# A change to a kernel

A Trainium2 kernel in raw Bass. Each change is traced through the code before it is run; then its result is given, and at the end why.

## The inputs

From the reference program:

~~~python
D_MODEL = 1024
BATCH = 1
SEQ = 512
DEPTH = 1
HEAD_DIM = 64
PLE_DIM = 256
RMS_EPS = 1e-6
DIL_HEADS = 8
DIL_PATTERNS = ((128, 1), (512, 4), (2048, 16))
DIL_BLOCK = 128
NSA_HEADS = 8
NSA_KV_HEADS = 2
CMP_BLOCK = 32
CMP_STRIDE = 16
CMP_HIDDEN = 256
SLC_BLOCK = 64
SLC_TOP_N = 16
SLC_FORCE = 1e9
WIN_SIZE = 512
WIN_BLOCK = 128
NSA_Q_CHUNK = 64
N_EXPERTS = 64
TOP_K = 8
N_GROUPS = 8
TOP_GROUPS = 4
EXPERT_HIDDEN = 256
SHARED_HIDDEN = 256
ROUTED_SCALE = 2.5
MOE_BLOCK = 256
A_WIDTH = DIL_HEADS * HEAD_DIM
B_WIDTH = NSA_HEADS * HEAD_DIM
KV_WIDTH = NSA_KV_HEADS * HEAD_DIM
IN_SIZES = (A_WIDTH, A_WIDTH, A_WIDTH, B_WIDTH, KV_WIDTH, KV_WIDTH, KV_WIDTH, KV_WIDTH, KV_WIDTH, KV_WIDTH, 3 * NSA_HEADS, D_MODEL, D_MODEL)
IN_COLS = sum(IN_SIZES)
kernel_name = "hybrid_dilated_nsa_moe_block"
~~~

The reference program's inputs, by name, type and shape:

~~~text
x: float32 [1, 512, 1024]
p: float32 [1, 1, 512, 256]
g_mix: float32 [1, 1024]
w_in: float32 [1, 1024, 4888]
cmp_pos_k: float32 [1, 32, 64]
cmp_w1_k: float32 [1, 2048, 256]
cmp_b1_k: float32 [1, 256]
cmp_w2_k: float32 [1, 256, 64]
cmp_pos_v: float32 [1, 32, 64]
cmp_w1_v: float32 [1, 2048, 256]
cmp_b1_v: float32 [1, 256]
cmp_w2_v: float32 [1, 256, 64]
w_branch_a: float32 [1, 512, 1024]
w_branch_b: float32 [1, 512, 1024]
w_out: float32 [1, 1024, 1024]
g_ffn: float32 [1, 1024]
w_router: float32 [1, 1024, 64]
router_bias: float32 [1, 64]
w_gate: float32 [1, 64, 1024, 256]
w_up: float32 [1, 64, 1024, 256]
w_down: float32 [1, 64, 256, 1024]
ws_gate: float32 [1, 1024, 256]
ws_up: float32 [1, 1024, 256]
ws_down: float32 [1, 256, 1024]
g_ple: float32 [1, 1024]
w_ple_gate: float32 [1, 1024, 1024]
w_ple: float32 [1, 256, 1024]
g_final: float32 [1024]
~~~

## The kernel

This version passes the check below. Parts that the changes do not touch are left out, as marked.

~~~python
from contextlib import ExitStack
import numpy as np
import concourse.bass as bass
from concourse import mybir
F32 = mybir.dt.float32
I32 = mybir.dt.int32
ALU = mybir.AluOpType
ACT = mybir.ActivationFunctionType
AX_X = mybir.AxisListType.X
P = 128
S = 512
D = 1024
NT = S // P
KD = D // P
DH = 64
NH = 8
PLE = 256
EPS = 1e-6
BIG = 1e30
WIDTH_A = NH * DH
COL_QA, COL_KA, COL_VA, COL_QB = 0, WIDTH_A, 2 * WIDTH_A, 3 * WIDTH_A
COL_KCR = 4 * WIDTH_A
COL_VCR, COL_KS, COL_VS, COL_KW, COL_VW, COL_GN = (COL_KCR + 128 * i for i in range(1, 7))
COL_GA = COL_GN + 3 * NH
COL_GB = COL_GA + D
CMP_STRIDE, CMP_BLOCK = 16, 32
NC = S // CMP_STRIDE - 1
NE = 64
NG = 8
EH = 256
CAP = 128
ROUTED_SCALE = 2.5
NOV = (S * 8 - NE) // CAP
NPAD = 2
# ... lines 35 to 74 left out
def build(nc, a, dbg=None):
# ... lines 76 to 78 left out
    xn2_d = nc.dram_tensor("xn2_rows", (S, D), F32, kind="Internal").ap()
    rows_d = nc.dram_tensor("expert_rows", (S * 8, D), F32, kind="Internal").ap()
    ctx = ExitStack()
    with ctx:
        def sb(name, shape, dt=F32):
            return ctx.enter_context(nc.sbuf_tensor("sb_" + name, shape, dt))
        def ps(name, shape, dt=F32):
            return ctx.enter_context(nc.psum_tensor(name, shape, dt))
        def sem(name):
            return ctx.enter_context(nc.semaphore(name))
        cst = sb("cst", [P, ncst])
        C = {k: cst[:, o:o + n] for k, (o, n) in place.items()}
        ident = C["ident"]
        h = sb("h", [P, NT, D])
        xnT = sb("xnT", [P, KD, S])
        y = sb("y", [P, NT, D])
        gateT = sb("gateT", [P, 2 * KD, S])
        r1 = sb("r1", [P, 6144])
        r2 = sb("r2", [P, 8192])
        r3 = sb("r3", [P, 8192])
        work = sb("work", [P, 7152])
        small = sb("small", [P, 448])
        bank = [ps(f"bank{i}", [P, 512]) for i in range(8)]
        def psv(i, *shape):
            n = int(np.prod(shape))
            v = bank[i][:, 0:n]
            if len(shape) == 2:
                return v.rearrange("p (a b) -> p a b", a=shape[0])
            return v
        def chunks(ap):
            return ap.rearrange("(k p) n -> p k n", p=P)
# ... lines 110 to 118 left out
        ms, rr = small[:, 96:100], small[:, 100:104]
        def load_norm_gain(eng, dst, src, s):
            eng.dma_start(dst, src.partition_broadcast(P)).then_inc(s, 16)
# ... lines 122 to 127 left out
            def _(sp):
                for t in range(NT):
                    sp.dma_start(h[:, t, :], a["x"][0, t * P:(t + 1) * P, :]).then_inc(s_x[t], 16)
                sp.dma_start(cst[:, :], a["cst"]).then_inc(s_cst, 16)
                sp.dma_start(gn_w, w_in[:, :, COL_GN:COL_GN + 24]).then_inc(s_gn, 16)
                for i, col in enumerate((COL_QA, COL_KA, COL_VA)):
                    sp.dma_start(wA[:, i], w_in[:, :, col:col + P]).then_inc(s_wA[i], 16)
                sp.dma_start(wfA, w_in[:, :, COL_GA:COL_GA + 256]).then_inc(s_wf, 16)
            @block.gpsimd
            def _(pool):
                load_norm_gain(pool, gbc, a["g_mix"][0], s_g)
                pool.wait_ge(s_cst, 16)
                for t in range(NT):
                    pool.wait_ge(s_ms, t + 1)
                    nc.gpsimd.tensor_tensor(rr[:, t:t + 1], ms[:, t:t + 1], C["nhalf"][:, 0:1], ALU.pow).then_inc(s_rr, 1)
            @block.vector
            def _(dve):
                for t in range(NT):
                    dve.wait_ge(s_x[t], 16)
                    norm_sums(dve, t, h[:, t, :], y[:, t, :], ms).then_inc(s_ms, 1)
                dve.wait_ge(s_g, 16)
                for t in range(NT):
                    dve.wait_ge(s_rr, t + 1)
                    nc.vector.scalar_tensor_tensor(out=y[:, t, :], in0=h[:, t, :], scalar=rr[:, t:t + 1], in1=gbc,
                                                   op0=ALU.mult, op1=ALU.mult).then_inc(s_xn, 1)
                for k in range(0, KD, 2):
                    dve.wait_ge(s_tp, k + 1)
                    nc.vector.tensor_copy(xnT[:, k, :], bank[k][:, :]).then_inc(s_tc, 1)
# ... lines 156 to 172 left out
            def _(act):
                for k in range(1, KD, 2):
                    act.wait_ge(s_tp, k + 1)
                    nc.scalar.copy(xnT[:, k, :], bank[k][:, :]).then_inc(s_ng, 1)
                act.wait_ge(s_nsa, 1)
                nc.scalar.activation(gates, psv(0, NT, 24), ACT.Sigmoid)
# ... lines 179 to 206 left out
        A = {n: sem("a_" + n) for n in names.split()}
        B = {n: sem("b_" + n) for n in names.split()}
# ... lines 209 to 215 left out
        BS, BT, BV, BJ, BF = (0, 1), 2, (3, 4), (5, 6), 7
# ... lines 217 to 386 left out
            def _(act):
                with act.Fori(0, 4) as it:
                    attend_act(act, unitsA, it, A, lambda u, w: rowsum[:, w:w + 1])
# ... lines 390 to 395 left out
            def _(sp):
                sp.wait_ge(B["projected"], 9)
                load_b_group(sp, w_in, wBk, wBq, wBv, 1, s_wB)
                sp.wait_ge(B["f_done"], 4)
                sp.dma_start(wfB, w_in[:, :, COL_GB + 512:COL_GB + 1024]).then_inc(s_wfB, 16)
                sp.wait_ge(B["projected"], 18)
                sp.dma_start(wo, chunks(a["w_out"][0])).then_inc(s_wo, 16)
                for i, n in enumerate("ab"):
                    sp.dma_start(wm[:, i], a["w_branch_" + n][0].rearrange("(k p) n -> p k n", p=P)).then_inc(s_wm, 16)
# ... lines 405 to 503 left out
            def _(act):
                with act.Fori(0, 2) as it:
                    for i in range(2):
                        act.wait_ge(s_hid, 2 * it + i + 1)
                        for c in range(2):
                            nc.scalar.activation(hTc[:, i, c, 0:NC], bank[BJ[1 - i]][:, c * 32:c * 32 + NC], ACT.Gelu_apprx_tanh,
                                                 bias=b1c[:, 2 * i + c:2 * i + c + 1]).then_inc(s_gelu, 1)
                    attend_act(act, unitsB, it, B, lambda u, w: rsum3[:, u["group"] % 2, u["br"]:u["br"] + 1])
        if "yb" in dbg:
            dump(nc, sem("d3"), dbg["yb"], y[:, :, 512:1024])
        mT = xnT
        yT = r1[:, 0:4096].rearrange("p (k n) -> p k n", k=KD)
        wsg = r1[:, 0:4096].rearrange("p (i k n) -> p i k n", i=2, k=KD)
        wsd = r1[:, 4096:6144].rearrange("p (c n) -> p c n", c=2)
        xn2T = gateT[:, 0:KD, :]
        wr = gateT[:, KD, 0:512].rearrange("p (k n) -> p k n", k=KD)
        rb = gateT[:, KD + 1, 0:NE]
        gbc2 = gateT[:, KD + 2:KD + 4, :].rearrange("p a b -> p (a b)")
        xpart = small[:, 96:104]
        NEP = NE + NPAD
        at = [0]
        def wk(n, *dims):
            v = work[:, at[0]:at[0] + n]
            at[0] += n
            if len(dims) == 2:
                return v.rearrange("p (a b) -> p a b", a=dims[0])
            if len(dims) == 3:
                return v.rearrange("p (a b c) -> p a b c", a=dims[0], b=dims[1])
            return v
        posm = wk(NEP * NT, NEP, NT)
        tokw = wk(NEP * NT * 3, NEP, NT, 3)
        wts = wk(NEP)
        dstf = wk(NEP)
        didx = wk(2).bitcast(I32)
        etab = wk(NOV).bitcast(I32)
        ntot = wk(1).bitcast(I32)
        q128 = wk(NOV)
        idx = wk(2).bitcast(I32)
        onehot = wk(NT * CAP, NT, CAP)
        xgT = wk(KD * CAP, KD, CAP)
        sg, hid = wk(EH), wk(EH)
        hT = wk(2 * CAP, 2, CAP)
        at_moe = at[0]
# ... lines 547 to 559 left out
        shid = y
        cn = "yt_done yt_dve yt_act sig merged_pe merged wo_done h_done ms rr xn stored xt_done xt_dve xt_act r_done sco mask pos_pe posd cnt_pe nov ov_pe gu_done silu hid hT_pe hT dn_done dn_out".split()
        M = {n: sem("m_" + n) for n in cn}
        s_ws, s_wr, s_g2, s_W = sem("s_ws"), sem("s_wr"), sem("s_g2"), [[sem(f"s_Wgu{b}"), sem(f"s_Wd{b}")] for b in range(2)]
        W = [r3[:, 0:6144], r2[:, 0:6144]]
        Wgu = [w[:, 0:4096].rearrange("p (i k n) -> p i k n", i=2, k=KD) for w in W]
        Wd = [w[:, 4096:6144].rearrange("p (c n) -> p c n", c=2) for w in W]
        xg = [r3[:, 6144 + b * D:6144 + (b + 1) * D] for b in range(2)]
        osb = [r2[:, 6144 + b * D:6144 + (b + 1) * D] for b in range(2)]
        def by_expert(name, par):
            if name == "w_down":
                v = a[name][0].rearrange("(e b) (p c) n -> e b p c n", b=2, c=2)
            else:
                v = a[name][0].rearrange("(e b) (p k) n -> e b p k n", b=2, k=KD)
            return v[:, par]
        def load_gu(sp, e2, par):
            for i, n in enumerate(("w_gate", "w_up")):
                sp.dma_start(Wgu[par][:, i], by_expert(n, par)[e2]).then_inc(s_W[par][0], 16)
        def load_d(sp, e2, par):
            sp.dma_start(Wd[par], by_expert("w_down", par)[e2]).then_inc(s_W[par][1], 16)
        with nc.Block() as block:
            @block.sync
            def _(sp):
                sp.wait_ge(M["merged"], KD)
                sp.dma_start(wr, chunks(a["w_router"][0])).then_inc(s_wr, 16)
                sp.dma_start(rb, a["router_bias"][0].partition_broadcast(P)).then_inc(s_wr, 16)
                sp.dma_start(gbc2, a["g_ffn"][0].partition_broadcast(P)).then_inc(s_g2, 16)
                for i, n in enumerate(("ws_gate", "ws_up")):
                    sp.dma_start(wsg[:, i], chunks(a[n][0])).then_inc(s_ws, 16)
                sp.dma_start(wsd, a["ws_down"][0].rearrange("(c p) n -> p c n", p=P)).then_inc(s_ws, 16)
                load_gu(sp, 0, 0)
                load_d(sp, 0, 0)
                for t in range(NT):
                    sp.wait_ge(M["xn"], t + 1)
                    sp.dma_start(xn2_d[t * P:(t + 1) * P, :], y[:, t, :]).then_inc(M["stored"], 16)
                sp.wait_ge(M["wo_done"], NT)
                load_gu(sp, 0, 1)
                load_d(sp, 0, 1)
                sp.wait_ge(M["stored"], 16 * NT)
            @block.gpsimd
            def _(pool):
                for t in range(NT):
                    pool.wait_ge(M["ms"], t + 1)
                    nc.gpsimd.tensor_tensor(xpart[:, 4 + t:5 + t], xpart[:, t:t + 1], C["nhalf"][:, 0:1], ALU.pow).then_inc(M["rr"], 1)
            @block.tensor
            def _(pe):
# ... lines 606 to 717 left out
            def _(dve):
# ... lines 719 to 740 left out
                    nc.vector.tensor_copy(xn2T[:, 0:4, t * P:(t + 1) * P], psv(4, 4, P)).then_inc(M["xt_dve"], 1)
# ... lines 742 to 838 left out
                for t in range(NT):
                    dve.wait_ge(M["silu"], t + 1)
                    nc.vector.tensor_tensor(shid[:, t, 0:EH], shid[:, t, 256:512], bank[t][:, EH:2 * EH], ALU.mult).then_inc(M["hid"], 1)
                for t in range(NT):
                    dve.wait_ge(M["dn_done"], t + 1)
                    for i in range(2):
                        hh = h[:, t, i * 512:(i + 1) * 512]
                        nc.vector.tensor_tensor(hh, hh, bank[5 + i if t % 2 == 0 else i][:, :], ALU.add).then_inc(M["dn_out"], 1)
        if "h1" in dbg:
            dump(nc, sem("d4"), dbg["h1"], h[:, :, :])
        if "wts" in dbg:
            dump(nc, sem("d5"), dbg["wts"], tokw[:, 0:NE])
        xg_f = [sem(f"s_xg{b}") for b in range(2)]
        stored = [sem(f"s_stored{b}") for b in range(2)]
        row_free = sem("s_row_free")
        dn = "oh list idx xt_pe xt_dve xt_act gu silu hid hT_pe hT dn o_dve o_act".split()
        E = {n: sem("e_" + n) for n in dn}
        BL, BX, BH, BT2, BO = 0, (1, 2), 3, 4, (5, 6)
        NIT = NE // 2
        wgp = gateT[:, 0:2 * KD, :].rearrange("p (k i) n -> p k (i n)", k=KD)
        wpl = work[:, 5104:7152].rearrange("p (c n) -> p c n", c=2)
        s_tail, s_xz, s_tick2, s_tick3 = sem("s_tail"), sem("s_xz"), sem("s_tick2"), sem("s_tick3")
        def list_products(pe, e, s):
            for t in range(NT):
                last = nc.tensor.matmul(bank[BL][:, 0:3], onehot[:, t, :], tokw[:, e, t, :], start=t == 0, stop=t == NT - 1)
            last.then_inc(s["list"], 1)
        def gathered_transposes(pe, half, src, s):
            rows = src.rearrange("q (p k) -> q k p", k=KD)
            for k in range(4 * half, 4 * half + 4):
                last = nc.tensor.transpose(bank[BX[half]][:, (k % 4) * P:(k % 4 + 1) * P], rows[:, k, :], ident)
            last.then_inc(s["xt_pe"], 1)
        def up_products(pe, wgu, s):
            for k in range(KD):
                last = nc.tensor.matmul(bank[BH][:, :], xgT[:, k, :], wgu[:, :, k, :], start=k == 0, stop=k == KD - 1)
            last.then_inc(s["gu"], 1)
        def hidden_transposes(pe, s):
            rows = hid.rearrange("q (p c) -> q c p", c=2)
            for c in range(2):
                last = nc.tensor.transpose(bank[BT2][:, c * P:(c + 1) * P], rows[:, c, :], ident)
            last.then_inc(s["hT_pe"], 1)
        def down_products(pe, wd, s):
            for i in range(2):
                for c in range(2):
                    last = nc.tensor.matmul(bank[BO[i]][:, :], hT[:, c, :], wd[:, c, i * 512:(i + 1) * 512],
                                            start=c == 0, stop=c == 1)
            last.then_inc(s["dn"], 1)
        with nc.Block() as block:
            @block.sync
            def _(sp):
                sp.dma_start(wgp, chunks(a["w_ple_gate"][0])).then_inc(s_tail, 16)
                with sp.Fori(1, NIT) as it:
                    for b in range(2):
                        sp.wait_ge(E["gu"], 2 * it + b - 1)
                        sp.sem_inc(s_tick3, 1)
                        load_gu(sp, it, b)
                        sp.wait_ge(E["dn"], 2 * it + b - 1)
                        sp.sem_inc(s_tick3, 1)
                        load_d(sp, it, b)
            @block.gpsimd
            def _(pool):
                def gather(b):
                    pool.indirect_dma_start(out=xg[b], out_offset=None, in_=xn2_d,
                                            in_offset=bass.IndirectOffsetOnAxis(ap=idx[:, b:b + 1], axis=0),
                                            bounds_check=S - 1, oob_is_err=False).then_inc(xg_f[b], 16)
                def scatter(b):
                    pool.indirect_dma_start(out=rows_d, out_offset=bass.IndirectOffsetOnAxis(ap=didx[:, b:b + 1], axis=0),
                                            in_=osb[b], in_offset=None, bounds_check=8 * S - 1, oob_is_err=False).then_inc(stored[b], 16)
                for b in range(2):
                    pool.sem_inc(row_free, 1)
                    nc.gpsimd.memset(xg[b], 0.0).then_inc(s_xz, 1)
                pool.wait_ge(s_xz, 2)
                for b in range(2):
                    pool.wait_ge(E["idx"], b + 1)
                    gather(b)
                with pool.Fori(0, NIT) as it:
                    for b in range(2):
                        pool.wait_ge(E["idx"], 2 * it + b + 3)
                        pool.sem_inc(s_tick2, 1)
                        gather(b)
                        pool.wait_ge(E["o_dve"], 2 * it + b + 2)
                        pool.wait_ge(E["o_act"], 2 * it + b + 2)
                        pool.sem_inc(s_tick2, 1)
                        scatter(b)
                        pool.wait_ge(stored[b], 16 * it + 16)
                        pool.sem_inc(row_free, 1)
                for b in range(2):
                    pool.wait_ge(xg_f[b], 16 * (NIT + 1))
            @block.tensor
            def _(pe):
                for b in range(2):
                    pe.wait_ge(E["oh"], b + 1)
                    list_products(pe, b, E)
                pe.wait_ge(xg_f[0], 16)
                gathered_transposes(pe, 0, xg[0], E)
                gathered_transposes(pe, 1, xg[0], E)
                with pe.Fori(0, NIT) as it:
                    for b in range(2):
                        n = 2 * it + b
                        pe.wait_ge(E["xt_dve"], n + 1)
                        pe.wait_ge(E["xt_act"], n + 1)
                        pe.wait_ge(s_W[b][0], 32 * it + 32)
                        up_products(pe, Wgu[b], E)
                        pe.wait_ge(xg_f[1 - b], 16 * it + 16 + 16 * b)
                        gathered_transposes(pe, 0, xg[1 - b], E)
                        pe.wait_ge(E["hid"], n + 1)
                        hidden_transposes(pe, E)
                        gathered_transposes(pe, 1, xg[1 - b], E)
                        pe.wait_ge(E["oh"], n + 3)
                        list_products(pe, n + 2, E)
                        pe.wait_ge(E["hT"], n + 1)
                        pe.wait_ge(s_W[b][1], 16 * it + 16)
                        pe.wait_ge(E["o_dve"], n + 1)
                        pe.wait_ge(E["o_act"], n + 1)
                        down_products(pe, Wd[b], E)
            @block.vector
            def _(dve):
                def one_hot(e):
                    nc.vector.tensor_tensor(onehot, C["slot"].unsqueeze(1).to_broadcast([P, NT, CAP]),
                                            posm[:, e, :].unsqueeze(2).to_broadcast([P, NT, CAP]), ALU.is_equal).then_inc(E["oh"], 1)
                def take_list(b, e, n):
                    dve.wait_ge(E["list"], n)
                    nc.vector.tensor_scalar(idx[:, b:b + 1], bank[BL][:, 0:1], float(S), None, ALU.add).then_inc(E["idx"], 1)
                    nc.vector.tensor_copy(wts[:, bass.ds(e, 1)], bank[BL][:, 1:2])
                    nc.vector.tensor_scalar(dstf[:, bass.ds(e, 1)], bank[BL][:, 2:3], float(8 * S), None, ALU.add)
                dve.sem_inc(E["o_dve"], 1)
                for b in range(2):
                    one_hot(b)
                    take_list(b, b, b + 1)
                dve.wait_ge(E["xt_pe"], 1)
                nc.vector.tensor_copy(xgT[:, 0:4, :], psv(BX[0], 4, P)).then_inc(E["xt_dve"], 1)
                with dve.Fori(0, NIT) as it:
                    for b in range(2):
                        n = 2 * it + b
                        one_hot(n + 2)
                        dve.wait_ge(E["xt_pe"], 2 * n + 3)
                        nc.vector.tensor_copy(xgT[:, 0:4, :], psv(BX[0], 4, P)).then_inc(E["xt_dve"], 1)
                        dve.wait_ge(E["silu"], n + 1)
                        nc.vector.tensor_tensor(hid, sg, bank[BH][:, EH:2 * EH], ALU.mult).then_inc(E["hid"], 1)
                        take_list(b, n + 2, n + 3)
                        dve.wait_ge(E["dn"], n + 1)
                        dve.wait_ge(row_free, n + 1)
                        nc.vector.tensor_copy(didx[:, b:b + 1], dstf[:, bass.ds(n, 1)])
                        nc.vector.tensor_scalar(osb[b][:, 0:512], bank[BO[0]][:, :], wts[:, bass.ds(n, 1)], None, ALU.mult).then_inc(E["o_dve"], 1)
            @block.scalar
            def _(act):
                act.sem_inc(E["o_act"], 1)
                act.wait_ge(E["xt_pe"], 2)
                nc.scalar.copy(xgT[:, 4:8, :], psv(BX[1], 4, P)).then_inc(E["xt_act"], 1)
                with act.Fori(0, NIT) as it:
                    for b in range(2):
                        n = 2 * it + b
                        act.wait_ge(E["gu"], n + 1)
                        nc.scalar.activation(sg, bank[BH][:, 0:EH], ACT.Silu).then_inc(E["silu"], 1)
                        act.wait_ge(E["hT_pe"], n + 1)
                        nc.scalar.copy(hT, psv(BT2, 2, P)).then_inc(E["hT"], 1)
                        act.wait_ge(E["xt_pe"], 2 * n + 4)
                        nc.scalar.copy(xgT[:, 4:8, :], psv(BX[1], 4, P)).then_inc(E["xt_act"], 1)
                        act.wait_ge(E["dn"], n + 1)
                        act.wait_ge(row_free, n + 1)
                        nc.scalar.activation(osb[b][:, 512:1024], bank[BO[1]][:, :], ACT.Copy, scale=wts[:, bass.ds(n, 1)]).then_inc(E["o_act"], 1)
        V = {n: sem("v_" + n) for n in dn + ["xg", "stored", "gate_up", "down", "slotq"]}
        slotq, w_v = sg[:, 0:CAP], sg[:, CAP:CAP + 1]
        with nc.Block() as block:
            @block.sync
            def _(sp):
                more = sp.value_load(ntot[0:1, 0:1], min_val=0, max_val=NOV)
                with sp.If(more > 0):
                    with sp.Fori(0, more) as j:
                        e = sp.value_load(etab[0:1, bass.ds(j, 1)], min_val=0, max_val=NE - 1)
                        for i, n in enumerate(("w_gate", "w_up")):
                            sp.dma_start(Wgu[0][:, i], a[n][0].rearrange("e (p k) n -> e p k n", k=KD)[e]).then_inc(V["gate_up"], 16)
                        sp.dma_start(Wd[0], a["w_down"][0].rearrange("e (p c) n -> e p c n", c=2)[e]).then_inc(V["down"], 16)
                        sp.wait_ge(V["stored"], 16 * j + 16)
                        sp.sem_inc(s_tick3, 1)
            @block.gpsimd
            def _(pool):
                more = pool.value_load(ntot[0:1, 0:1], min_val=0, max_val=NOV)
                with pool.If(more > 0):
                    with pool.Fori(0, more) as j:
                        pool.wait_ge(V["idx"], j + 1)
                        pool.sem_inc(s_tick2, 1)
                        pool.indirect_dma_start(out=xg[0], out_offset=None, in_=xn2_d,
                                                in_offset=bass.IndirectOffsetOnAxis(ap=idx[:, 0:1], axis=0),
                                                bounds_check=S - 1, oob_is_err=False).then_inc(V["xg"], 16)
                        pool.wait_ge(V["o_act"], j + 1)
                        pool.sem_inc(s_tick2, 1)
                        pool.indirect_dma_start(out=rows_d, out_offset=bass.IndirectOffsetOnAxis(ap=didx[:, 0:1], axis=0),
                                                in_=osb[0], in_offset=None, bounds_check=8 * S - 1, oob_is_err=False).then_inc(V["stored"], 16)
                        pool.wait_ge(V["stored"], 16 * j + 16)
            @block.tensor
            def _(pe):
                more = pe.value_load(ntot[0:1, 0:1], min_val=0, max_val=NOV)
                with pe.If(more > 0):
                    with pe.Fori(0, more) as j:
                        e = pe.value_load(etab[0:1, bass.ds(j, 1)], min_val=0, max_val=NE - 1)
                        pe.wait_ge(V["oh"], j + 1)
                        list_products(pe, e, V)
                        pe.wait_ge(V["xg"], 16 * j + 16)
                        gathered_transposes(pe, 0, xg[0], V)
                        gathered_transposes(pe, 1, xg[0], V)
                        pe.wait_ge(V["xt_dve"], j + 1)
                        pe.wait_ge(V["gate_up"], 32 * j + 32)
                        up_products(pe, Wgu[0], V)
                        pe.wait_ge(V["hid"], j + 1)
                        hidden_transposes(pe, V)
                        pe.wait_ge(V["hT"], j + 1)
                        pe.wait_ge(V["down"], 16 * j + 16)
                        down_products(pe, Wd[0], V)
                        pe.wait_ge(V["o_act"], j + 1)
            @block.vector
            def _(dve):
                more = dve.value_load(ntot[0:1, 0:1], min_val=0, max_val=NOV)
                with dve.If(more > 0):
                    with dve.Fori(0, more) as j:
# ... lines 1053 to 1058 left out
                        nc.vector.tensor_scalar(idx[:, 0:1], bank[BL][:, 0:1], float(S), None, ALU.add).then_inc(V["idx"], 1)
# ... lines 1060 to 1066 left out
                        nc.vector.tensor_tensor(hid, hid, bank[BH][:, EH:2 * EH], ALU.mult).then_inc(V["hid"], 1)
                        dve.wait_ge(V["hT_pe"], j + 1)
                        nc.vector.tensor_copy(hT, psv(BT2, 2, P)).then_inc(V["hT"], 1)
                        dve.wait_ge(V["dn"], j + 1)
                        for half in range(2):
                            last = nc.vector.tensor_scalar(osb[0][:, 512 * half:512 * half + 512], bank[BO[half]][:, :], w_v, None, ALU.mult)
                        last.then_inc(V["o_act"], 1)
                        dve.wait_ge(V["stored"], 16 * j + 16)
            @block.scalar
            def _(act):
                more = act.value_load(ntot[0:1, 0:1], min_val=0, max_val=NOV)
                with act.If(more > 0):
                    with act.Fori(0, more) as j:
                        act.wait_ge(V["gu"], j + 1)
                        nc.scalar.activation(hid, bank[BH][:, 0:EH], ACT.Silu).then_inc(V["silu"], 1)
                        act.wait_ge(V["hid"], j + 1)
        prow = r1[:, 0:1024].rearrange("p (t n) -> p t n", t=NT)
        pTt = r1[:, 1024:2048].rearrange("p (c n) -> p c n", c=2)
        gple, gfin = r1[:, 2048:3072], r1[:, 3072:4096]
        xn3, sigt = r1[:, 4096:5120], r1[:, 5120:6144]
        rows8 = [r2[:, 0:8192].rearrange("p (j n) -> p j n", j=8), r3[:, 0:8192].rearrange("p (j n) -> p j n", j=8)]
        xn3T = xnT[:, :, 0:2 * P].rearrange("p k (b n) -> p b k n", b=2)
        tn = "p_tp p_tc emb_pe emb ms rr xn xt_pe xt gate_pe sig gated ms2 rr2 out junk".split()
        T = {n: sem("t_" + n) for n in tn}
        s_rows = [sem(f"t_rows{t}") for t in range(NT)]
        s_p, s_gp, s_wpl, s_out = sem("s_p"), sem("s_gp"), sem("s_wpl"), sem("s_out")
        part = small[:, 96:112]
        with nc.Block() as block:
            @block.sync
            def _(sp):
                sp.dma_start(prow, a["p"][0, 0].rearrange("(t p) n -> p t n", p=P)).then_inc(s_p, 16)
                sp.dma_start(wpl, a["w_ple"][0].rearrange("(c p) n -> p c n", p=P)).then_inc(s_wpl, 16)
                sp.dma_start(gple, a["g_ple"][0].partition_broadcast(P)).then_inc(s_gp, 16)
                sp.dma_start(gfin, a["g_final"].partition_broadcast(P)).then_inc(s_gp, 16)
                for t in range(NT):
                    if t >= 2:
                        sp.wait_ge(T["ms"], t - 1)
                    sp.dma_start(rows8[t % 2], rows_d[t * 8 * P:(t + 1) * 8 * P, :].rearrange("(p j) n -> p j n", j=8)).then_inc(s_rows[t], 16)
                for t in range(NT):
                    sp.wait_ge(T["out"], t + 1)
                    sp.dma_start(a["out"][0, t * P:(t + 1) * P, :], h[:, t, :]).then_inc(s_out, 16)
                sp.wait_ge(s_out, 16 * NT)
            @block.gpsimd
            def _(pool):
                for t in range(NT):
                    for n, (m, r) in enumerate((("ms", "rr"), ("ms2", "rr2"))):
                        if n == 1 and t == 0:
                            continue
                        tt = t - n
                        pool.wait_ge(T[m], tt + 1)
                        nc.gpsimd.tensor_tensor(part[:, 8 * n + 4 + tt:8 * n + 5 + tt], part[:, 8 * n + tt:8 * n + tt + 1],
                                                C["nhalf"][:, 0:1], ALU.pow).then_inc(T[r], 1)
                pool.wait_ge(T["ms2"], NT)
                nc.gpsimd.tensor_tensor(part[:, 15:16], part[:, 11:12], C["nhalf"][:, 0:1], ALU.pow).then_inc(T["rr2"], 1)
# ... lines 1121 to 1175 left out
                        nc.vector.tensor_tensor(y[:, t, cols], y[:, t, cols], sigt[:, cols], ALU.mult).then_inc(T["gated"], 1)
# ... lines 1177 to 1209 left out
def dump(nc, s, dst, src):
    with nc.Block() as block:
        @block.sync
        def _(sp):
            sp.dma_start(dst, src).then_inc(s, 16)
            sp.wait_ge(s, 16)
_INS = ["x", "p", "g_mix", "w_in", "cmp_pos_k", "cmp_w1_k", "cmp_b1_k", "cmp_w2_k", "cmp_pos_v", "cmp_w1_v", "cmp_b1_v",
        "cmp_w2_v", "w_branch_a", "w_branch_b", "w_out", "g_ffn", "w_router", "router_bias", "w_gate", "w_up", "w_down",
        "ws_gate", "ws_up", "ws_down", "g_ple", "w_ple_gate", "w_ple", "g_final"]
def kernel(**inputs):
# ... lines 1220 to 1224 left out
    a = {n[3:]: nc.dram_tensor(n, v.shape, mybir.dt.from_np(v.dtype), kind="ExternalInput").ap() for n, v in arrays.items()}
    a["out"] = nc.dram_tensor("out_0", (1, S, D), F32, kind="ExternalOutput").ap()
# ... lines 1227 to 1230 left out
~~~

## The check

Each version is built for the chip and then run in the instruction-level simulator with its race detector on. The run must end, and the outputs must be finite and agree with the reference within bounds. A version can fail by a data race, a semaphore race, a deadlock, NaN or inf, wrong values, a read of memory that it has not written, or a refusal by the build. The simulator fills memory that was never written with NaN and refuses most reads of bytes that still belong to an earlier tile.

## Change 1, to the kernel above

~~~diff
--- before.py
+++ after.py
@@ -90,14 +90,16 @@
         C = {k: cst[:, o:o + n] for k, (o, n) in place.items()}
         ident = C["ident"]
         h = sb("h", [P, NT, D])
-        xnT = sb("xnT", [P, KD, S])
         y = sb("y", [P, NT, D])
         gateT = sb("gateT", [P, 2 * KD, S])
         r1 = sb("r1", [P, 6144])
-        r2 = sb("r2", [P, 8192])
-        r3 = sb("r3", [P, 8192])
         work = sb("work", [P, 7152])
         small = sb("small", [P, 448])
+        front = ExitStack()
+        ctx.enter_context(front)
+        xnT = front.enter_context(nc.sbuf_tensor("sb_xnT", [P, KD, S], F32))
+        r2 = front.enter_context(nc.sbuf_tensor("sb_r2", [P, 8192], F32))
+        r3 = front.enter_context(nc.sbuf_tensor("sb_r3", [P, 8192], F32))
         bank = [ps(f"bank{i}", [P, 512]) for i in range(8)]
         def psv(i, *shape):
             n = int(np.prod(shape))
@@ -513,8 +515,8 @@
             dump(nc, sem("d3"), dbg["yb"], y[:, :, 512:1024])
         mT = xnT
         yT = r1[:, 0:4096].rearrange("p (k n) -> p k n", k=KD)
-        wsg = r1[:, 0:4096].rearrange("p (i k n) -> p i k n", i=2, k=KD)
-        wsd = r1[:, 4096:6144].rearrange("p (c n) -> p c n", c=2)
+        wsg = r3[:, 0:4096].rearrange("p (i k n) -> p i k n", i=2, k=KD)
+        wsd = r3[:, 4096:6144].rearrange("p (c n) -> p c n", c=2)
         xn2T = gateT[:, 0:KD, :]
         wr = gateT[:, KD, 0:512].rearrange("p (k n) -> p k n", k=KD)
         rb = gateT[:, KD + 1, 0:NE]
@@ -540,7 +542,6 @@
         q128 = wk(NOV)
         idx = wk(2).bitcast(I32)
         onehot = wk(NT * CAP, NT, CAP)
-        xgT = wk(KD * CAP, KD, CAP)
         sg, hid = wk(EH), wk(EH)
         hT = wk(2 * CAP, 2, CAP)
         at_moe = at[0]
@@ -560,23 +561,14 @@
         shid = y
         cn = "yt_done yt_dve yt_act sig merged_pe merged wo_done h_done ms rr xn stored xt_done xt_dve xt_act r_done sco mask pos_pe posd cnt_pe nov ov_pe gu_done silu hid hT_pe hT dn_done dn_out".split()
         M = {n: sem("m_" + n) for n in cn}
-        s_ws, s_wr, s_g2, s_W = sem("s_ws"), sem("s_wr"), sem("s_g2"), [[sem(f"s_Wgu{b}"), sem(f"s_Wd{b}")] for b in range(2)]
-        W = [r3[:, 0:6144], r2[:, 0:6144]]
-        Wgu = [w[:, 0:4096].rearrange("p (i k n) -> p i k n", i=2, k=KD) for w in W]
-        Wd = [w[:, 4096:6144].rearrange("p (c n) -> p c n", c=2) for w in W]
-        xg = [r3[:, 6144 + b * D:6144 + (b + 1) * D] for b in range(2)]
-        osb = [r2[:, 6144 + b * D:6144 + (b + 1) * D] for b in range(2)]
-        def by_expert(name, par):
-            if name == "w_down":
-                v = a[name][0].rearrange("(e b) (p c) n -> e b p c n", b=2, c=2)
-            else:
-                v = a[name][0].rearrange("(e b) (p k) n -> e b p k n", b=2, k=KD)
-            return v[:, par]
-        def load_gu(sp, e2, par):
-            for i, n in enumerate(("w_gate", "w_up")):
-                sp.dma_start(Wgu[par][:, i], by_expert(n, par)[e2]).then_inc(s_W[par][0], 16)
-        def load_d(sp, e2, par):
-            sp.dma_start(Wd[par], by_expert("w_down", par)[e2]).then_inc(s_W[par][1], 16)
+        s_ws, s_wr, s_g2 = sem("s_ws"), sem("s_wr"), sem("s_g2")
+        s_raw, s_wd = [sem("s_raw_gate"), sem("s_raw_up")], [sem("s_wd0"), sem("s_wd1")]
+        raw = r1[:, 0:4096].rearrange("p (i n) -> p i n", i=2)
+        xg = [r1[:, 4096 + b * D:4096 + (b + 1) * D] for b in range(2)]
+        Wd = [y[:, 2 * b:2 * b + 2, :] for b in range(2)]
+        def load_gu(sp, e, i):
+            w = a[("w_gate", "w_up")[i]][0].rearrange("e (p k) n -> e p (k n)", k=KD)
+            sp.dma_start(raw[:, i, :], w[e]).then_inc(s_raw[i], 16)
         with nc.Block() as block:
             @block.sync
             def _(sp):
@@ -588,13 +580,10 @@
                     sp.dma_start(wsg[:, i], chunks(a[n][0])).then_inc(s_ws, 16)
                 sp.dma_start(wsd, a["ws_down"][0].rearrange("(c p) n -> p c n", p=P)).then_inc(s_ws, 16)
                 load_gu(sp, 0, 0)
-                load_d(sp, 0, 0)
+                load_gu(sp, 0, 1)
                 for t in range(NT):
                     sp.wait_ge(M["xn"], t + 1)
                     sp.dma_start(xn2_d[t * P:(t + 1) * P, :], y[:, t, :]).then_inc(M["stored"], 16)
-                sp.wait_ge(M["wo_done"], NT)
-                load_gu(sp, 0, 1)
-                load_d(sp, 0, 1)
                 sp.wait_ge(M["stored"], 16 * NT)
             @block.gpsimd
             def _(pool):
@@ -848,16 +837,32 @@
             dump(nc, sem("d4"), dbg["h1"], h[:, :, :])
         if "wts" in dbg:
             dump(nc, sem("d5"), dbg["wts"], tokw[:, 0:NE])
+        front.close()
+        F32R = mybir.dt.float32r
+        back = ExitStack()
+        ctx.enter_context(back)
+        w_hl = back.enter_context(nc.sbuf_tensor("sb_w_hl", [P, 2, 2, 4096], F32R))
+        xgT_hl = back.enter_context(nc.sbuf_tensor("sb_xgT_hl", [P, 2, KD, CAP], F32R))
+        osb_t = back.enter_context(nc.sbuf_tensor("sb_rows_out", [P, 2, D], F32))
+        osb = [osb_t[:, b, :] for b in range(2)]
         xg_f = [sem(f"s_xg{b}") for b in range(2)]
         stored = [sem(f"s_stored{b}") for b in range(2)]
         row_free = sem("s_row_free")
-        dn = "oh list idx xt_pe xt_dve xt_act gu silu hid hT_pe hT dn o_dve o_act".split()
+        dn = "oh list idx xt_pe xt_hi xt_lo hi lo gu silu hid hT_pe hT dn o_dve o_act".split()
         E = {n: sem("e_" + n) for n in dn}
         BL, BX, BH, BT2, BO = 0, (1, 2), 3, 4, (5, 6)
-        NIT = NE // 2
         wgp = gateT[:, 0:2 * KD, :].rearrange("p (k i) n -> p k (i n)", k=KD)
         wpl = work[:, 5104:7152].rearrange("p (c n) -> p c n", c=2)
         s_tail, s_xz, s_tick2, s_tick3 = sem("s_tail"), sem("s_xz"), sem("s_tick2"), sem("s_tick3")
+        def load_down(sp, e, b):
+            w = a["w_down"][0].rearrange("e (p c) n -> e p c n", c=2)
+            sp.dma_start(Wd[b], w[e]).then_inc(s_wd[b], 16)
+        def run(eng, step):
+            step(0, 0, 0, first=True)
+            with eng.Fori(0, NE // 2 - 1) as it:
+                step(it * 2 + 1, 1, it)
+                step(it * 2 + 2, 0, it + 1)
+            step(NE - 1, 1, NE // 2 - 1, final=True)
         def list_products(pe, e, s):
             for t in range(NT):
                 last = nc.tensor.matmul(bank[BL][:, 0:3], onehot[:, t, :], tokw[:, e, t, :], start=t == 0, stop=t == NT - 1)
@@ -867,10 +872,14 @@
             for k in range(4 * half, 4 * half + 4):
                 last = nc.tensor.transpose(bank[BX[half]][:, (k % 4) * P:(k % 4 + 1) * P], rows[:, k, :], ident)
             last.then_inc(s["xt_pe"], 1)
-        def up_products(pe, wgu, s):
+        def split_up_products(pe, b):
+            w = w_hl[:, b].rearrange("p z (i k n) -> p z i k n", i=2, k=KD)
+            n = 0
             for k in range(KD):
-                last = nc.tensor.matmul(bank[BH][:, :], xgT[:, k, :], wgu[:, :, k, :], start=k == 0, stop=k == KD - 1)
-            last.then_inc(s["gu"], 1)
+                for zx, zw in ((0, 0), (0, 1), (1, 0)):
+                    last = nc.tensor.matmul(bank[BH][:, :], xgT_hl[:, zx, k, :], w[:, zw, :, k, :], start=n == 0, stop=n == 3 * KD - 1)
+                    n += 1
+            last.then_inc(E["gu"], 1)
         def hidden_transposes(pe, s):
             rows = hid.rearrange("q (p c) -> q c p", c=2)
             for c in range(2):
@@ -885,24 +894,36 @@
         with nc.Block() as block:
             @block.sync
             def _(sp):
+                load_down(sp, 0, 0)
+                for i in range(2):
+                    sp.wait_ge(E["lo"], i + 1)
+                    load_gu(sp, 1, i)
+                load_down(sp, 1, 1)
                 sp.dma_start(wgp, chunks(a["w_ple_gate"][0])).then_inc(s_tail, 16)
-                with sp.Fori(1, NIT) as it:
+                with sp.Fori(1, NE // 2) as it:
                     for b in range(2):
-                        sp.wait_ge(E["gu"], 2 * it + b - 1)
+                        e = it * 2 + b
+                        for i in range(2):
+                            sp.wait_ge(E["lo"], 2 * (it * 2 + b) + i - 1)
+                            sp.sem_inc(s_tick3, 1)
+                            load_gu(sp, e, i)
+                        sp.wait_ge(E["dn"], it * 2 + b - 1)
                         sp.sem_inc(s_tick3, 1)
-                        load_gu(sp, it, b)
-                        sp.wait_ge(E["dn"], 2 * it + b - 1)
-                        sp.sem_inc(s_tick3, 1)
-                        load_d(sp, it, b)
+                        load_down(sp, e, b)
             @block.gpsimd
             def _(pool):
                 def gather(b):
                     pool.indirect_dma_start(out=xg[b], out_offset=None, in_=xn2_d,
                                             in_offset=bass.IndirectOffsetOnAxis(ap=idx[:, b:b + 1], axis=0),
                                             bounds_check=S - 1, oob_is_err=False).then_inc(xg_f[b], 16)
-                def scatter(b):
+                def scatter(e, b, it):
+                    pool.wait_ge(E["o_dve"], e + 1)
+                    pool.wait_ge(E["o_act"], e + 1)
+                    pool.sem_inc(s_tick2, 1)
                     pool.indirect_dma_start(out=rows_d, out_offset=bass.IndirectOffsetOnAxis(ap=didx[:, b:b + 1], axis=0),
                                             in_=osb[b], in_offset=None, bounds_check=8 * S - 1, oob_is_err=False).then_inc(stored[b], 16)
+                    pool.wait_ge(stored[b], 16 * it + 16)
+                    pool.sem_inc(row_free, 1)
                 for b in range(2):
                     pool.sem_inc(row_free, 1)
                     nc.gpsimd.memset(xg[b], 0.0).then_inc(s_xz, 1)
@@ -910,94 +931,128 @@
                 for b in range(2):
                     pool.wait_ge(E["idx"], b + 1)
                     gather(b)
-                with pool.Fori(0, NIT) as it:
-                    for b in range(2):
-                        pool.wait_ge(E["idx"], 2 * it + b + 3)
+                def step(e, b, it, first=False, final=False):
+                    if not final:
+                        pool.wait_ge(E["idx"], e + 3)
                         pool.sem_inc(s_tick2, 1)
                         gather(b)
-                        pool.wait_ge(E["o_dve"], 2 * it + b + 2)
-                        pool.wait_ge(E["o_act"], 2 * it + b + 2)
-                        pool.sem_inc(s_tick2, 1)
-                        scatter(b)
-                        pool.wait_ge(stored[b], 16 * it + 16)
-                        pool.sem_inc(row_free, 1)
-                for b in range(2):
-                    pool.wait_ge(xg_f[b], 16 * (NIT + 1))
+                    if not first:
+                        scatter(e - 1, 1 - b, it if b else it - 1)
+                run(pool, step)
+                scatter(NE - 1, 1, NE // 2 - 1)
+                pool.wait_ge(xg_f[0], 16 * (NE // 2 + 1))
             @block.tensor
             def _(pe):
+                def move_rows(n_gathered, b):
+                    pe.wait_ge(xg_f[b], n_gathered)
+                    gathered_transposes(pe, 0, xg[b], E)
+                    gathered_transposes(pe, 1, xg[b], E)
+                def down(e, b, it):
+                    pe.wait_ge(E["hT"], e + 1)
+                    pe.wait_ge(s_wd[b], 16 * it + 16)
+                    pe.wait_ge(E["o_dve"], e + 1)
+                    pe.wait_ge(E["o_act"], e + 1)
+                    down_products(pe, Wd[b], E)
                 for b in range(2):
                     pe.wait_ge(E["oh"], b + 1)
                     list_products(pe, b, E)
-                pe.wait_ge(xg_f[0], 16)
-                gathered_transposes(pe, 0, xg[0], E)
-                gathered_transposes(pe, 1, xg[0], E)
-                with pe.Fori(0, NIT) as it:
-                    for b in range(2):
-                        n = 2 * it + b
-                        pe.wait_ge(E["xt_dve"], n + 1)
-                        pe.wait_ge(E["xt_act"], n + 1)
-                        pe.wait_ge(s_W[b][0], 32 * it + 32)
-                        up_products(pe, Wgu[b], E)
-                        pe.wait_ge(xg_f[1 - b], 16 * it + 16 + 16 * b)
-                        gathered_transposes(pe, 0, xg[1 - b], E)
-                        pe.wait_ge(E["hid"], n + 1)
-                        hidden_transposes(pe, E)
-                        gathered_transposes(pe, 1, xg[1 - b], E)
-                        pe.wait_ge(E["oh"], n + 3)
-                        list_products(pe, n + 2, E)
-                        pe.wait_ge(E["hT"], n + 1)
-                        pe.wait_ge(s_W[b][1], 16 * it + 16)
-                        pe.wait_ge(E["o_dve"], n + 1)
-                        pe.wait_ge(E["o_act"], n + 1)
-                        down_products(pe, Wd[b], E)
+                move_rows(16, 0)
+                def step(e, b, it, first=False, final=False):
+                    pe.wait_ge(E["xt_lo"], 2 * e + 2)
+                    pe.wait_ge(E["lo"], 2 * e + 2)
+                    split_up_products(pe, b)
+                    if not final:
+                        move_rows(16 * it + 16 + 16 * b, 1 - b)
+                        pe.wait_ge(E["oh"], e + 3)
+                        list_products(pe, e + 2, E)
+                    if not first:
+                        down(e - 1, 1 - b, it if b else it - 1)
+                    pe.wait_ge(E["hid"], e + 1)
+                    hidden_transposes(pe, E)
+                run(pe, step)
+                down(NE - 1, 1, NE // 2 - 1)
             @block.vector
             def _(dve):
                 def one_hot(e):
                     nc.vector.tensor_tensor(onehot, C["slot"].unsqueeze(1).to_broadcast([P, NT, CAP]),
                                             posm[:, e, :].unsqueeze(2).to_broadcast([P, NT, CAP]), ALU.is_equal).then_inc(E["oh"], 1)
-                def take_list(b, e, n):
-                    dve.wait_ge(E["list"], n)
+                def take_list(e, b):
+                    dve.wait_ge(E["list"], e + 1)
                     nc.vector.tensor_scalar(idx[:, b:b + 1], bank[BL][:, 0:1], float(S), None, ALU.add).then_inc(E["idx"], 1)
                     nc.vector.tensor_copy(wts[:, bass.ds(e, 1)], bank[BL][:, 1:2])
                     nc.vector.tensor_scalar(dstf[:, bass.ds(e, 1)], bank[BL][:, 2:3], float(8 * S), None, ALU.add)
+                def rest_of_weights(e, b):
+                    for i in range(2):
+                        dve.wait_ge(E["hi"], 2 * e + i + 1)
+                        cols = slice(2048 * i, 2048 * i + 2048)
+                        nc.vector.tensor_tensor(w_hl[:, b, 1, cols], raw[:, i, :], w_hl[:, b, 0, cols].bitcast(F32),
+                                                ALU.subtract).then_inc(E["lo"], 1)
+                def rest_of_rows(e):
+                    for half in range(2):
+                        dve.wait_ge(E["xt_hi"], 2 * e + half + 1)
+                        ks = slice(4 * half, 4 * half + 4)
+                        nc.vector.tensor_tensor(xgT_hl[:, 1, ks, :], psv(BX[half], 4, P), xgT_hl[:, 0, ks, :].bitcast(F32),
+                                                ALU.subtract).then_inc(E["xt_lo"], 1)
+                def rows_out(e, b):
+                    dve.wait_ge(E["dn"], e + 1)
+                    dve.wait_ge(row_free, e + 1)
+                    nc.vector.tensor_copy(didx[:, b:b + 1], dstf[:, bass.ds(e, 1)])
+                    nc.vector.tensor_scalar(osb[b][:, 0:512], bank[BO[0]][:, :], wts[:, bass.ds(e, 1)], None, ALU.mult).then_inc(E["o_dve"], 1)
                 dve.sem_inc(E["o_dve"], 1)
                 for b in range(2):
                     one_hot(b)
-                    take_list(b, b, b + 1)
-                dve.wait_ge(E["xt_pe"], 1)
-                nc.vector.tensor_copy(xgT[:, 0:4, :], psv(BX[0], 4, P)).then_inc(E["xt_dve"], 1)
-                with dve.Fori(0, NIT) as it:
-                    for b in range(2):
-                        n = 2 * it + b
-                        one_hot(n + 2)
-                        dve.wait_ge(E["xt_pe"], 2 * n + 3)
-                        nc.vector.tensor_copy(xgT[:, 0:4, :], psv(BX[0], 4, P)).then_inc(E["xt_dve"], 1)
-                        dve.wait_ge(E["silu"], n + 1)
-                        nc.vector.tensor_tensor(hid, sg, bank[BH][:, EH:2 * EH], ALU.mult).then_inc(E["hid"], 1)
-                        take_list(b, n + 2, n + 3)
-                        dve.wait_ge(E["dn"], n + 1)
-                        dve.wait_ge(row_free, n + 1)
-                        nc.vector.tensor_copy(didx[:, b:b + 1], dstf[:, bass.ds(n, 1)])
-                        nc.vector.tensor_scalar(osb[b][:, 0:512], bank[BO[0]][:, :], wts[:, bass.ds(n, 1)], None, ALU.mult).then_inc(E["o_dve"], 1)
+                    take_list(b, b)
+                rest_of_weights(0, 0)
+                rest_of_rows(0)
+                def step(e, b, it, first=False, final=False):
+                    if not final:
+                        one_hot(e + 2)
+                        rest_of_weights(e + 1, 1 - b)
+                        rest_of_rows(e + 1)
+                    dve.wait_ge(E["silu"], e + 1)
+                    nc.vector.tensor_tensor(hid, sg, bank[BH][:, EH:2 * EH], ALU.mult).then_inc(E["hid"], 1)
+                    if not final:
+                        take_list(e + 2, b)
+                    if not first:
+                        rows_out(e - 1, 1 - b)
+                run(dve, step)
+                rows_out(NE - 1, 1)
             @block.scalar
             def _(act):
+                def round_weights(e, b, it):
+                    for i in range(2):
+                        act.wait_ge(s_raw[i], 16 * e + 16)
+                        nc.scalar.copy(w_hl[:, b, 0, 2048 * i:2048 * i + 2048], raw[:, i, :]).then_inc(E["hi"], 1)
+                def round_rows(e):
+                    for half in range(2):
+                        act.wait_ge(E["xt_pe"], 2 * e + half + 1)
+                        nc.scalar.copy(xgT_hl[:, 0, 4 * half:4 * half + 4, :], psv(BX[half], 4, P)).then_inc(E["xt_hi"], 1)
+                def rows_out(e, b):
+                    act.wait_ge(E["dn"], e + 1)
+                    act.wait_ge(row_free, e + 1)
+                    nc.scalar.activation(osb[b][:, 512:1024], bank[BO[1]][:, :], ACT.Copy, scale=wts[:, bass.ds(e, 1)]).then_inc(E["o_act"], 1)
                 act.sem_inc(E["o_act"], 1)
-                act.wait_ge(E["xt_pe"], 2)
-                nc.scalar.copy(xgT[:, 4:8, :], psv(BX[1], 4, P)).then_inc(E["xt_act"], 1)
-                with act.Fori(0, NIT) as it:
-                    for b in range(2):
-                        n = 2 * it + b
-                        act.wait_ge(E["gu"], n + 1)
-                        nc.scalar.activation(sg, bank[BH][:, 0:EH], ACT.Silu).then_inc(E["silu"], 1)
-                        act.wait_ge(E["hT_pe"], n + 1)
-                        nc.scalar.copy(hT, psv(BT2, 2, P)).then_inc(E["hT"], 1)
-                        act.wait_ge(E["xt_pe"], 2 * n + 4)
-                        nc.scalar.copy(xgT[:, 4:8, :], psv(BX[1], 4, P)).then_inc(E["xt_act"], 1)
-                        act.wait_ge(E["dn"], n + 1)
-                        act.wait_ge(row_free, n + 1)
-                        nc.scalar.activation(osb[b][:, 512:1024], bank[BO[1]][:, :], ACT.Copy, scale=wts[:, bass.ds(n, 1)]).then_inc(E["o_act"], 1)
-        V = {n: sem("v_" + n) for n in dn + ["xg", "stored", "gate_up", "down", "slotq"]}
+                round_weights(0, 0, 0)
+                round_rows(0)
+                def step(e, b, it, first=False, final=False):
+                    if not final:
+                        if not first:
+                            act.wait_ge(E["gu"], e)
+                        round_weights(e + 1, 1 - b, it)
+                    act.wait_ge(E["gu"], e + 1)
+                    nc.scalar.activation(sg, bank[BH][:, 0:EH], ACT.Silu).then_inc(E["silu"], 1)
+                    if not final:
+                        round_rows(e + 1)
+                    if not first:
+                        rows_out(e - 1, 1 - b)
+                    act.wait_ge(E["hT_pe"], e + 1)
+                    nc.scalar.copy(hT, psv(BT2, 2, P)).then_inc(E["hT"], 1)
+                run(act, step)
+                rows_out(NE - 1, 1)
+        V = {n: sem("v_" + n) for n in "oh list idx xg xt_pe xt_dve gate_up gu silu hid hT_pe hT down dn o_act stored".split()}
         slotq, w_v = sg[:, 0:CAP], sg[:, CAP:CAP + 1]
+        xgT = osb_t[:, 1, :].rearrange("p (k n) -> p k n", k=KD)
+        wgu = raw.rearrange("p i (k n) -> p i k n", k=KD)
         with nc.Block() as block:
             @block.sync
             def _(sp):
@@ -1006,7 +1061,7 @@
                     with sp.Fori(0, more) as j:
                         e = sp.value_load(etab[0:1, bass.ds(j, 1)], min_val=0, max_val=NE - 1)
                         for i, n in enumerate(("w_gate", "w_up")):
-                            sp.dma_start(Wgu[0][:, i], a[n][0].rearrange("e (p k) n -> e p k n", k=KD)[e]).then_inc(V["gate_up"], 16)
+                            sp.dma_start(raw[:, i, :], a[n][0].rearrange("e (p k) n -> e p (k n)", k=KD)[e]).then_inc(V["gate_up"], 16)
                         sp.dma_start(Wd[0], a["w_down"][0].rearrange("e (p c) n -> e p c n", c=2)[e]).then_inc(V["down"], 16)
                         sp.wait_ge(V["stored"], 16 * j + 16)
                         sp.sem_inc(s_tick3, 1)
@@ -1038,7 +1093,9 @@
                         gathered_transposes(pe, 1, xg[0], V)
                         pe.wait_ge(V["xt_dve"], j + 1)
                         pe.wait_ge(V["gate_up"], 32 * j + 32)
-                        up_products(pe, Wgu[0], V)
+                        for k in range(KD):
+                            last = nc.tensor.matmul(bank[BH][:, :], xgT[:, k, :], wgu[:, :, k, :], start=k == 0, stop=k == KD - 1)
+                        last.then_inc(V["gu"], 1)
                         pe.wait_ge(V["hid"], j + 1)
                         hidden_transposes(pe, V)
                         pe.wait_ge(V["hT"], j + 1)
@@ -1080,13 +1137,17 @@
                         act.wait_ge(V["gu"], j + 1)
                         nc.scalar.activation(hid, bank[BH][:, 0:EH], ACT.Silu).then_inc(V["silu"], 1)
                         act.wait_ge(V["hid"], j + 1)
+        back.close()
+        xnT = sb("xn3T", [P, KD, 2 * P])
+        r2 = sb("rows_even", [P, 8192])
+        r3 = sb("rows_odd", [P, 8192])
         prow = r1[:, 0:1024].rearrange("p (t n) -> p t n", t=NT)
         pTt = r1[:, 1024:2048].rearrange("p (c n) -> p c n", c=2)
         gple, gfin = r1[:, 2048:3072], r1[:, 3072:4096]
         xn3, sigt = r1[:, 4096:5120], r1[:, 5120:6144]
         rows8 = [r2[:, 0:8192].rearrange("p (j n) -> p j n", j=8), r3[:, 0:8192].rearrange("p (j n) -> p j n", j=8)]
-        xn3T = xnT[:, :, 0:2 * P].rearrange("p k (b n) -> p b k n", b=2)
-        tn = "p_tp p_tc emb_pe emb ms rr xn xt_pe xt gate_pe sig gated ms2 rr2 out junk".split()
+        xn3T = xnT[:, :, :].rearrange("p k (b n) -> p b k n", b=2)
+        tn = "p_tp p_tc emb_pe emb ms rr xn xt_pe xt gate_pe sig gated ms2 rr2 out".split()
         T = {n: sem("t_" + n) for n in tn}
         s_rows = [sem(f"t_rows{t}") for t in range(NT)]
         s_p, s_gp, s_wpl, s_out = sem("s_p"), sem("s_gp"), sem("s_wpl"), sem("s_out")
~~~

### Trace

1. The diff in order.
 - Allocation: xnT, r2 and r3 move to a stack `front`, after work and small.
 - wsg and wsd move from r1 to r3[0:6144]. xgT leaves `work`, so sg, hid and hT are packed differently.
 - s_W becomes s_raw and s_wd. raw = r1[0:4096], xg = r1[4096:6144], Wd = halves of y.
 - The block-4 SP drops its `wo_done` wait and three loads.
 - `front.close()`; then w_hl, xgT_hl (F32R) and osb_t are allocated.
 - Expert block: all five queues are rewritten, all but SP's around `run(eng, step)`. Semaphores hi, lo, xt_hi and xt_lo are new.
 - Overflow block: raw, Wd[0], and xgT in osb_t[:,1]; the V names change.
 - Tail: new xnT, r2 and r3; "junk" is dropped.

2. Space. front holds 16+32+32 = 80 KiB. back holds 2·2·4096·4 = 64 KiB, plus 2·8·128·4 = 8 KiB, plus 8 KiB, which is 80 KiB. The tail holds 8+32+32 = 72 KiB. The peak does not grow.

3. Does the earlier load into r3 hit live data? The old code wrote r3[0:6144] with `load_gu(sp, 0, 0)` and `load_d(sp, 0, 0)` behind `sp.wait_ge(M["merged"], KD)`, and wrote all of r1 behind the same wait. wsg, wsd and raw now use the same ranges behind that same wait, so both are free. The dropped `wo_done` wait guarded r2 only, and r2 is no longer loaded there. router and shared_up are unseen.

4. Shapes. `raw[:, i, :]` is 2048 = 8·256 elements. w_hl[:, b] splits as z,i,k,n = 2,2,8,256, so `w[:, zw, :, k, :]` is [P,2,256], 512 columns, one bank. The start flag falls at n==0 and stop at n==23 = 3·8−1. Feature row p*8+k agrees with the transposes of "(p k)". Wd[b] is [P,2,1024] and matches "(p c) n". The hi parts are written by an ACT copy into F32R; the lo parts by a DVE subtract with one PSUM input at most. All are written before use.

5. Raw weights. Expert 0: s_raw = 16, ACT gives hi 1,2, DVE gives lo 1,2. SP waits lo≥1 and lo≥2, then loads expert 1. In the loop at e=2: lo≥3 and lo≥4 are exactly the two halves of expert 1. At e=63: lo≥125,126 are expert 62's halves (2·62+1, +2). ACT waits 16e+16 with one load in flight per semaphore. This holds.

6. w_hl buffers. In step e ACT writes buffer 1-b for expert e+1. Its last reader is up(e−1), closed by `act.wait_ge(E["gu"], e)`. DVE's lo write follows hi, hence the same wait. At e=0 buffer 1 is fresh.

7. xgT_hl has one copy. round_rows(e+1) comes after `act.wait_ge(E["gu"], e + 1)`, so up(e) has finished. PE overwrites banks 1 and 2 for e+1 only after `pe.wait_ge(E["xt_lo"], 2 * e + 2)`, when ACT and DVE have both read them. DVE reads each bank after xt_hi of that half, so the two readers do not meet in one bank.

8. Gathers. Step e=1, b=1, it=0: `move_rows(32, 0)` is the second gather into xg[0], for expert 2. Step e=2, b=0, it=1: 32 on xg[1], expert 3. Step 62, it=31: 512 on xg[1], the 32nd gather. Pool refills xg[b] after idx≥e+3. That follows list_products(e+2), which PE issues after the transposes of expert e; the Trainium skill's TensorE page states that matmuls complete in program order. idx[:, b] is rewritten only after that list product, and PE had by then waited for expert e's gather.

9. Wd: load_down(2,0) waits dn≥1, which is down(0). load_down(63,1) waits dn≥62, which is down(61). PE waits 16·it+16. These agree.

10. Output rows. DVE begins with `dve.sem_inc(E["o_dve"], 1)` and ACT with `act.sem_inc(E["o_act"], 1)`. So before any rows_out both stand at 1; after rows_out(0) they stand at 2, and after rows_out(e) at e+2. PE's down(e) waits e+1, meaning rows_out(e−1) has emptied banks 5 and 6: correct for PE.

11. Does the scatter use the same bias? The old line was `pool.wait_ge(E["o_dve"], 2 * it + b + 2)`, which is n+2. The new one inside `def scatter(e, b, it)` is `pool.wait_ge(E["o_dve"], e + 1)`, likewise for o_act. It could be right if the argument were one ahead, so the call is checked: `scatter(e - 1, 1 - b, it if b else it - 1)` in step e. At step 1 this is scatter(0, 0, 0), sending osb[0] and didx[:,0], which are expert 0's. It waits for 1, and the opening sem_inc already meets that.

12. Can another wait stand in for it? Before scatter(0) Pool waits idx≥4, from take_list(3, 1) in DVE's step 1. DVE's step 1 runs take_list(3, 1) and only afterwards rows_out(0, 0), which itself waits dn≥1. PE in step 1 issues list_products(3) before down(0). So idx≥4 arrives ahead of down(0). row_free is incremented by Pool and orders nothing in this direction. The gather wait says nothing of osb. Hence the scatter reads osb[0] and didx[:, 0] with no order against the DVE write of didx, the DVE write of columns 0:512 and the ACT write of 512:1024.

13. Middle: scatter(30) waits 31, reached by rows_out(29). Last: `scatter(NE - 1, 1, NE // 2 - 1)` waits 64, reached by rows_out(62), while rows_out(63) gives 65. Every expert's scatter is one increment short.

14. Consequences beyond the race: scatter(0) can finish early and raise row_free, so nothing hangs. The rows sent would be stale or unwritten bytes of osb, with didx stale; the out-of-bounds setting drops bad indices silently. Those outcomes come from the same fault. osb lies over bytes that the front tensors used, so a never-written fault is less direct than the race.

15. Overflow block: osb[0] goes out after V["o_act"] ≥ j+1, which has no bias there. xgT in osb_t[:,1] is free since stored[1]≥512 was waited. Some of its DVE lines are left out, so names used there cannot be checked.

16. Weighing: weights, rows, gathers and space are covered by the lines quoted. The scatter wait lacks the bias and leaves an unordered read of osb and didx against DVE and ACT writes on every schedule, from expert 0 on. The forecast is a data race, with an uninitialised read or wrong rows as the lesser alternatives.

Verdict before the run: it fails with a data race (chance of passing: 3 in 100).

### Result

The version read memory that it had not written, or went out of bounds.

~~~text
RuntimeError: Attempt to read data for sbuf tensor sb_rows_out (id: 18) accessed memory that's potentially conflicting with
  - sb_r3 (line 102, 
~~~

## Trying a fix

Steps 11 to 13 found it. The conflicting read is osb[0] in sb_rows_out, 72 to 80 KiB into space where sb_r3 held 48 to 80. Line 102 declares sb_r3; the message is cut there. Both scatter waits need e + 2, counting the opening increment.

~~~diff
--- before.py
+++ after.py
@@ -918,6 +918,6 @@
                                             bounds_check=S - 1, oob_is_err=False).then_inc(xg_f[b], 16)
                 def scatter(e, b, it):
-                    pool.wait_ge(E["o_dve"], e + 1)
-                    pool.wait_ge(E["o_act"], e + 1)
+                    pool.wait_ge(E["o_dve"], e + 2)
+                    pool.wait_ge(E["o_act"], e + 2)
                     pool.sem_inc(s_tick2, 1)
                     pool.indirect_dma_start(out=rows_d, out_offset=bass.IndirectOffsetOnAxis(ap=didx[:, b:b + 1], axis=0),
~~~

Count e + 2 is reached only after both halves of expert e are in osb and didx is copied. The added risk is a deadlock, but rows_out(e) needs row_free at e + 1, supplied by the two opening increments and scatter(e - 2). The final wait, 65, is reached by rows_out(63). The remaining risk is a fault that the early stop hid, in the float32r products or the overflow block, where lines are missing. Chance of passing: 86 in 100.

The patched version passed the check.

The passing run bears out the forecast: with both waits at `e + 2` there is no deadlock, and no second fault shows on the inputs run. The patch cures the fault and gives up only the unsafe overlap of a scatter with its own writers. PE's `e + 1` and the overflow block's `j + 1` are right as they stand. The patched version was not run on a chip. The KiB offsets give the whole of `sb_rows_out`, of which `osb[0]` is the first half, and assume that `back` reuses the released space in order.

## Why change 1 failed

The deciding rule comes from the check's description: most reads of bytes that still belong to an earlier tile are refused. Expert 0's scatter is the first reader of `osb`, and with its waits already met it could run before anything had written there.

Before the change, `pool.wait_ge(E["o_dve"], 2 * it + b + 2)` and its o_act twin counted the opening increment, so both halves were written first. `osb` also lay in r2, which was not released.

The fault is not only the simulator's (not run on a chip): by the code, the DMA may send stale bytes to rows chosen by an unwritten or stale didx, and each later scatter is one increment short.

The trace in hindsight. Steps 10 to 13 reached the lines and the arithmetic. The slip is in step 14, "a never-written fault is less direct than the race", repeated in step 16 as a "lesser" alternative. That ranking was assumed without following the first trip in time.

At expert 0 nothing in the expert block has yet written `osb_t`; its first writers are the two rows_out(0). Step 14 had noted that these bytes had been front's, while the stated check refuses such a read. `front.close()` followed by `osb_t = back.enter_context(nc.sbuf_tensor("sb_rows_out", [P, 2, D], F32))` showed it beforehand.

Step 12 also goes too far in "So idx≥4 arrives ahead of down(0)": PE goes on from `list_products(pe, e + 2, E)` to down(0) without waiting for idx, so those two are not ordered. What the code fixes is that idx≥4 comes ahead of DVE's rows_out(0), and that nothing holds the scatter until either rows_out(0) is done.

The missing order that the trace named is real, and the patched version supplies it; the form of the report was misjudged.

To carry over. When a wait on a counter with an opening increment is moved into a helper with a new index, recompute its value for the first call. If it comes up short and the buffer was just allocated over released space, ask whether anything has written the buffer yet: the first report may be the unwritten read, not the race.
